# A change to a kernel

A Trainium2 kernel in raw Bass. Each change is traced through the code before it is run; then its result is given, and at the end why.

## The inputs

From the reference program:

~~~python
D_MODEL = 1024
BATCH = 1
SEQ = 512
DEPTH = 1
GRID_W = 64
N_Q_HEADS = 16
N_KV_HEADS = 4
HEAD_DIM = 64
ROPE_THETA = 10000.0
Q_BLOCK = 128
SSD_EXPAND = 2
D_INNER = SSD_EXPAND * D_MODEL
SSD_HEAD_DIM = 64
N_SSD_HEADS = D_INNER // SSD_HEAD_DIM
N_SSD_GROUPS = 4
D_STATE = 128
D_CONV = 5
CHUNK = 128
D_FF = 4 * D_MODEL
EPS = 1e-6
ATTN_Q_DIM = N_Q_HEADS * HEAD_DIM
ATTN_KV_DIM = N_KV_HEADS * HEAD_DIM
CONV_DIM = D_INNER + 2 * N_SSD_GROUPS * D_STATE
D_IN_PROJ = ATTN_Q_DIM + 2 * ATTN_KV_DIM + CONV_DIM + D_INNER + 2 * N_SSD_HEADS + 2 * D_MODEL
DEPTH_2 = 2
N_A = max(1, DEPTH_2 // 2)
N_B = DEPTH_2 - N_A
D_RNN = 1280
RNN_BLOCKS = 10
RNN_BW = D_RNN // RNN_BLOCKS
CONV_WIDTH = 4
LRU_C = 8.0
N_HEADS = 8
QK_NOPE = 128
QK_ROPE = 64
V_DIM = 128
KV_RANK = 256
Q_RANK = 384
ATTN_SCALE = (QK_NOPE + QK_ROPE) ** -0.5
_drawn_inputs = setup_inputs
def setup_inputs(seed=0):
    out = dict(first_inputs(seed))
    for name, value in second_inputs(seed + 1).items():
        if name != "x":
            out[name + "_2"] = value
    return out
def setup_inputs(seed=0):
    import zlib
    import numpy as np
    out = dict(_drawn_inputs(seed))
    spreads = {}
    factors = {'norm1_w': 8.0,
     'norm2_w': 5.822,
     'q_norm_w': 8.0,
     'k_norm_w': 8.0,
     'conv_b': 8.0,
     'ssd_D': 8.0,
     'ssd_norm_w': 8.0,
     'norm_a_2': 4.027,
     'b_rg_2': 8.0,
     'b_ig_2': 8.0,
     'norm_kv_2': 8.0,
     'kv_norm_2': 8.0,
     'norm_b_2': 8.0,
     'q_norm_2': 8.0,
     'final_norm_2': 2.839}
    for name, (base, spread) in spreads.items():
        noise = np.random.default_rng([zlib.crc32(name.encode()), seed]).standard_normal(out[name].shape)
        drawn = base * np.exp(spread * noise) if base else spread * noise
        out[name] = __import__('jax').numpy.asarray(drawn.astype(out[name].dtype))
    for name, factor in factors.items():
        out[name] = (out[name] * factor).astype(out[name].dtype)
    return out
~~~

## The kernel

This version passes the check below. Parts that the changes do not touch are left out, as marked.

~~~python
from contextlib import ExitStack
import concourse.bass as bass
from concourse import mybir
F32 = mybir.dt.float32
F32R = mybir.dt.float32r
BF16 = mybir.dt.bfloat16
ALU = mybir.AluOpType
ACT = mybir.ActivationFunctionType
AX = mybir.AxisListType.X
P = 128
D_MODEL, SEQ = 1024, 512
N_Q, N_KV, HD = 16, 4, 64
D_INNER, N_GROUPS, D_STATE, N_SSD = 2048, 4, 128, 32
D_FF = 4096
D_RNN, RNN_BLOCKS = 1280, 10
N_HEADS, QK_NOPE, QK_ROPE, V_DIM, KV_RANK, Q_RANK = 8, 128, 64, 128, 256, 384
EPS = 1e-6
# ... lines 18 to 23 stand in the diff
QT = N_Q * HD // P
Q_RING = 4
KVT = N_KV * HD // P
FQ = D_FF // D_MODEL
RT = D_RNN // P
# ... lines 29 to 34 left out
BPS = 4
SLAB = BPS * P
# ... lines 37 to 42 stand in the diff
PCOL, _n = {}, 0
for _name, _w in _PRM:
# ... lines 45 to 48 left out
QK = [(kind, t) for t in range(QT) for kind in ("k", "q") if kind == "q" or t < KVT]
# ... lines 50 to 53 left out
N_EARLY = 6
# ... lines 55 to 82 left out
    def tile(name, blocks, advance=True):
        nonlocal at
        tiles[name] = (len(tiles), at, blocks)
        if advance:
            at += blocks
            order.append((name, blocks))
# ... lines 89 to 98 left out
    tile(("B", 0), KT)
# ... lines 100 to 120 left out
        tile(("wo", m), KT)
    for f in range(FQ):
        for m in range(KT):
            tile(("m1", f, m), KT)
        for m in range(KT):
            tile(("m2", f, m), KT)
    for kind, n in RNN_STEPS:
# ... lines 128 to 136 left out
        tile(("ck", t), KT)
# ... lines 138 to 156 left out
        tile(("ob", m), KT)
    fill_slab()
    return tiles, order, at // BPS
TILES, ORDER, N_SLABS = plan()
# ... lines 161 to 181 left out
NORM_AT, STAT_AT, _n = {}, {}, 0
# ... lines 183 to 185 left out
TOKEN_NORMS = [name for name, _ in NORMS if name not in QK_AT]
ROOT_AT = {name: j for j, name in enumerate(TOKEN_NORMS)}
POOLED = {"ssd": PAIRS - 1, "n2": KT - 2, "na": KT - 1, "nkv": KT - 1, "fin": KT - 2}
POOL_AT, SUM_AT, SQ_USED, _p, _s = {}, {}, [], 0, 0
for _name, _w in NORMS:
    POOL_AT[_name] = _p
# ... lines 192 to 201 left out
    SUM_AT[_name] = _s
# ... lines 203 to 212 left out
def slab_of(name):
    return TILES[name][1] // BPS
# ... lines 215 to 228 left out
def build(nc, d):
    with ExitStack() as ctx:
# ... lines 231 to 241 left out
        raw = [sb(f"w_raw{b}", [P, SLAB]) for b in range(RAW_RING)]
        whi = [sb(f"w_hi{b}", [P, SLAB], F32R) for b in range(RING)]
        wlo = [sb(f"w_lo{b}", [P, SLAB], F32R) for b in range(RING)]
        xF = sb("x_stream", [P, KT, SEQ])
        aH, aL = sb("a_hi", [P, KT, SEQ], F32R), sb("a_lo", [P, KT, SEQ], F32R)
# ... lines 247 to 251 left out
        small = sb("small", [P, 320])
        t = [sb(f"tmp{i}", [P, SEQ]) for i in range(6)]
        sq = [sb(f"sq{i}", [P, SEQ]) for i in range(2)]
        sq_sum = sb("square_sum", [P, SEQ])
        std, rstd, rs_ssd = sb("std", [P, SEQ]), sb("rstd", [P, SEQ]), sb("rstd_ssd", [P, SEQ])
        roots = sb("roots_by_token", [P, NCH * len(TOKEN_NORMS)])
        ident, trif, trib, ones, blk64 = (cst[:, i * P:(i + 1) * P] for i in range(5))
# ... lines 259 to 262 left out
        modc, gain1, gain2 = small[:, 0:48], small[:, 48:56], small[:, 56:64]
        csl, cth, eps = small[:, 64:72], small[:, 72:80], small[:, 80:81]
        w05, cwh, hbr = small[:, 82:98], small[:, 98:242], small[:, 242:262]
        nsp, lt = small[:, 262:272], small[:, 272:312]
        nsp2 = lt[:, 0:RT]
# ... lines 268 to 273 stand in the diff
                csB = sb("cs_rows", [P, 4, SEQ])
                Ex = sb("C_decayed", [P, 4, SEQ])
                Dm = sb("M", [P, 4, SEQ])
# ... lines 277 to 282 left out
                R2 = 2 * N_SSD
                dtT, csT, aT, wS, decB, dtw = (sb(n, [P, NCH, R2]) for n in ("dt", "cs", "a", "dt_decay", "chunk_decay",
# ... lines 285 to 291 stand in the diff
                kHL = [sb(f"k_hi_over_lo{g}", [P, SEQ], F32R) for g in range(N_KV)]
# ... lines 293 to 300 left out
            with Arena():
                cH, cL = sb("c_hi", [P, KT, SEQ], F32R), sb("c_lo", [P, KT, SEQ], F32R)
# ... lines 303 to 330 left out
        bank = [ctx.enter_context(nc.psum_tensor(f"bank{i}", [P, SEQ], F32)) for i in range(8)]
        PST = CB = bank[2]
        XT, STF, STB, YP = bank[3:7]
        M, S, OP, DEN = bank[3:5], bank[5:7], bank[7], bank[4]
        ADA = bank[7]
# ... lines 336 to 340 left out
        HALF_SUMS, HALF_ROWS = (bank[2], bank[7]), (bank[2], bank[4])
# ... lines 342 to 346 left out
        w_in = [sem(f"slab_in{b}") for b in range(RAW_RING)]
        hi_done, lo_done = sem("slab_hi"), sem("slab_lo")
        gemm_done = sem("tile_done")
        evac = [sem(f"tile_evacuated{b}") for b in range(8)]
        v_step, a_step = sem("vector_step"), sem("scalar_step")
        vec_prep = sem("vector_prep")
# ... lines 353 to 357 left out
        sq_ready, stat_mm, std_ready, rstd_ready = sem("square"), sem("square_summed"), sem("std"), sem("rstd")
        rows_ready, rows_kept, qk_std, qk_inv = sem("rstd_rows"), sem("rstd_rows_kept"), sem("qk_std"), sem("qk_rstd")
        sq_added = sem("squares_added")
        nfull = sem("normed")
        hiA, hiB, hiC, hiY, hiK, hiX = (sem(f"hi_{n}") for n in "ABCYKX")
        rdyA, rdyB, rdyC, rdyY, rdyK, rdyX = (sem(f"ready_{n}") for n in "ABCYKX")
        dt_turned = sem("dt_turned")
        sp_x, sp_e = sem("softplus_arg"), sem("softplus_exp")
        a_ready, cs_done, cs_ev, tot_e, cs_sb, cs_dram = (sem(n) for n in ("dt_a", "cs_psum", "cs_tok", "decay_arg",
                                                                           "cs_rows_sb", "cs_rows_dram"))
        wdec, decb = sem("decay_state"), sem("decay_chunk")
        dt_floor, ln_ready, lncs_ready, raw_exp, exp_masked, x_kept = (sem(n) for n in (
# ... lines 370 to 397 left out
        def wait_tile(eng, name):
            eng.wait_ge(gemm_done, TILES[name][0] + 1)
        def wait_evac(eng, name):
            b, used = BANK_OF[name]
            eng.wait_ge(evac[b], used + 1)
        def gb(name):
            return bank[BANK_OF[name][0]]
        def inc_evac(ins, name):
            ins.then_inc(evac[BANK_OF[name][0]], 1)
        def by_token(norm):
            return roots[:, NCH * ROOT_AT[norm]:NCH * (ROOT_AT[norm] + 1)]
        def r32(ap):
# ... lines 410 to 417 stand in the diff
            for n, dst in (("prm", prm), ("cst", cst), ("cstb", cstb)):
                sp.dma_start(dst[:, :], d[n]).then_inc(s_in, 16)
            for half in range(2):
                k = slice(half * KT // 2, (half + 1) * KT // 2)
                sp.dma_start(xF[:, k, :], d["x"][:, k, :]).then_inc(s_x[half], 16)
            for p in range(KT):
                sp.dma_start(piece[p][:, :, :], d["ada"][p].rearrange("p (k n) -> p k n", k=2)).then_inc(ada_in[p], 16)
                if p == KT // 2:
                    sp.dma_start(raw[0][:, :], d["ws"][0]).then_inc(w_in[0], 16)
            for s in range(1, RAW_RING):
                sp.dma_start(raw[s][:, :], d["ws"][s]).then_inc(w_in[s], 16)
# ... lines 429 to 446 left out
        def _(pool):
            def fill_attention():
                parts = [(vv[:, :, :, HD:HD + 1], 1.0)]
# ... lines 450 to 453 left out
            def add_square(norm, k):
# ... lines 455 to 460 left out
                else:
                    pool.wait_ge(sq_added, step)
                    first = sq_sum
                nc.gpsimd.tensor_tensor(sq_sum[:, :], first[:, :], sq[n % 2][:, :], ALU.add).then_inc(sq_added, 1)
            squares = {}
# ... lines 466 to 481 left out
            heads = {}
            for h in range(N_HEADS):
                last = ("gh", h + 2) if h + 2 < N_HEADS else ("qn", min(h + 1, N_HEADS - 1))
# ... lines 485 to 500 left out
            masked_at = {}
            for i in range(PAIRS):
                masked_at.setdefault(slab_of(between(i)[0]) + AHEAD + 1, []).append(i)
# ... lines 504 to 516 stand in the diff
                for i in masked_at.get(s, ()):
                    mask_exponents(i)
                for norm, k in squares.get(s, ()):
# ... lines 520 to 522 left out
                if s == fill_at:
                    pool.wait_ge(lo_done, s)
# ... lines 525 to 527 left out
                if turns_of_ring > 1:
                    with pool.Fori(s, s + turns_of_ring * POOL_TURN, POOL_TURN) as s0:
                        for j in range(POOL_TURN):
# ... lines 531 to 537 stand in the diff
        def _(act):
            a = Steps(act, a_step)
            A = nc.scalar.activation
            state = {"hi": 0}
            def hi_upto(s):
                while state["hi"] <= min(s, N_SLABS - 1):
                    n = state["hi"]
                    act.wait_ge(w_in[n % RAW_RING], 16 * (n // RAW_RING + 1))
                    if n >= RING:
                        act.wait_ge(gemm_done, LAST_TILE.get(n - RING, 0) + 1)
                    A(whi[n % RING][:, :], raw[n % RAW_RING][:, :], ACT.Copy).then_inc(hi_done, 1)
                    state["hi"] += 1
# ... lines 550 to 558 left out
            def root(norm, scale):
                act.wait_ge(stat_mm, SUM_AT[norm])
                A(by_token(norm), PST[:, 0:NCH], ACT.Sqrt, bias=eps, scale=scale).then_inc(std_ready, 1)
# ... lines 562 to 603 left out
            def z_act(i):
                tile_in(("z", i))
                if i >= 2:
# ... lines 607 to 613 stand in the diff
            act.wait_ge(s_rates, 16)
            A(tbc[:, R2:2 * R2], tbc[:, R2:2 * R2], ACT.Exp).then_inc(sp_e, 1)
            act.wait_ge(lam_e, 1)
            A(lt[:, RT:2 * RT], lt[:, 0:RT], ACT.Exp).then_inc(lam_l, 1)
            def first_tap(name):
# ... lines 619 to 622 left out
                A(t[q % 2][:, :], gb(name)[:, :], ACT.Identity, scale=cwh[:, 2 * 24 + i:2 * 24 + i + 1],
                  bias=cwh[:, 5 * 24 + i:5 * 24 + i + 1]).then_inc(tap_done, 1)
            first_tap(("B", 0))
            first_tap(("C", 0))
            act.wait_ge(dt_floor, 1)
            A(lnT[:, :, :], lnT[:, :, :], ACT.Ln).then_inc(ln_ready, 1)
# ... lines 629 to 637 left out
            def load_cs(i):
                src = d["cs"].rearrange("(d h) n -> d h n", d=2)[:, 2 * i:2 * i + 2, :]
# ... lines 640 to 772 left out
            for m in range(KT):
# ... lines 774 to 785 left out
                A(cH[:, m, :], t[4 + m % 2][:, :], ACT.Copy, scale=0.5).then_inc(hiC, 1)
                hi_upto(slab_of(("gs" if m + 1 < N_EARLY else "ga", m + 1) if m + 1 < KT else ("wo", 0)) + AHEAD)
# ... lines 788 to 805 stand in the diff
                    tile_in(("m1", f, m))
# ... lines 807 to 809 left out
                    wait_evac(act, ("m1", f, m))
                    A(bH[:, m, :], t[2 + n % 2][:, :], ACT.Square).then_inc(hiB, 1)
                for m in range(KT):
                    hi_upto(slab_of(("m2", f, m)) + AHEAD)
                    if f == FQ - 1:
                        wait_evac(act, ("m2", f, m))
                        A(aH[:, m, :], xF[:, m, :], ACT.Copy, scale=col("na", m)).then_inc(hiA, 1)
# ... lines 817 to 820 left out
            def conv_first(n):
# ... lines 822 to 825 left out
                A(xacc[n % XB][:, :], gb(("xb", n))[:, :], ACT.Identity, scale=col("cw2", 3 * RT + n),
                  bias=col("cb2", n)).then_inc(c20, 1)
# ... lines 828 to 832 left out
            def gates(n):
# ... lines 834 to 842 left out
                inc_evac(A(t[4 + n % 2][:, :], gb(("ig", n))[:, :], ACT.Tanh, scale=0.5,
                           bias=hbr[:, RT + n:RT + n + 1]), ("ig", n))
# ... lines 845 to 1005 left out
        def _(pe):
            mm = nc.tensor.matmul
            def start(name):
                b, used = BANK_OF[name]
                if used:
                    pe.wait_ge(evac[b], used)
                elif b == 2:
                    pe.wait_ge(ck_x, CKT + CQT)
            def weights(name):
                _, at, blocks = TILES[name]
                for n in range(at, at + blocks):
                    if n == at or n % BPS == 0:
                        pe.wait_ge(lo_done, n // BPS + 1)
                    yield n // BPS % RING, (n % BPS) * P
            def split_mm(out, lh, ll, rh, rl, first, last):
                mm(out, lh, rh, start=first, stop=False)
                mm(out, lh, rl, start=False, stop=False)
                return mm(out, ll, rh, start=False, stop=last)
# ... lines 1024 to 1027 left out
            def feature_tile(name, hi, lo, ready=None, mid=None):
                start(name)
                blocks = TILES[name][2]
                for k, (b, o) in enumerate(weights(name)):
                    if ready:
                        made, n = ready(k) if callable(ready) else (ready[0], ready[1] + k + 1)
                        pe.wait_ge(rounded_of(made), n)
                        mm(gb(name)[:, :], whi[b][:, o:o + P], hi(k), start=(k == 0), stop=False)
                        mm(gb(name)[:, :], wlo[b][:, o:o + P], hi(k), start=False, stop=False)
                        pe.wait_ge(made, n)
                        ins = mm(gb(name)[:, :], whi[b][:, o:o + P], lo(k), start=False, stop=(k == blocks - 1))
                    else:
                        ins = split_mm(gb(name)[:, :], whi[b][:, o:o + P], wlo[b][:, o:o + P], hi(k), lo(k), k == 0,
                                       k == blocks - 1)
                    if mid and k == blocks // 2 - 1:
                        mid()
                ins.then_inc(gemm_done, 1)
            def tile_pair(names, hi, lo, ready):
                for name in names:
                    start(name)
                blocks = TILES[names[0]][2]
                for k, parts in enumerate(zip(*(weights(name) for name in names))):
                    made, n = ready(k)
                    pe.wait_ge(rounded_of(made), n)
                    for name, (b, o) in zip(names, parts):
                        mm(gb(name)[:, :], whi[b][:, o:o + P], hi(k), start=(k == 0), stop=False)
                        mm(gb(name)[:, :], wlo[b][:, o:o + P], hi(k), start=False, stop=False)
                    pe.wait_ge(made, n)
                    for name, (b, o) in zip(names, parts):
                        ins = mm(gb(name)[:, :], whi[b][:, o:o + P], lo(k), start=False, stop=(k == blocks - 1))
                        if k == blocks - 1:
                            ins.then_inc(gemm_done, 1)
            def in_a(k):
                return aH[:, k, :]
            def in_a_lo(k):
                return aL[:, k, :]
# ... lines 1064 to 1072 left out
            def stat(norm, k):
                n0, w = STAT_AT[norm]
                pooled = POOLED.get(norm, 0)
                if k < pooled:
                    return
                if pooled and k == pooled:
                    pe.wait_ge(sq_added, POOL_AT[norm] + pooled - 1)
                    sum_squares(sq_sum, True, False)
                pe.wait_ge(sq_ready, n0 + k + 1)
                sum_squares(sq[(n0 + k) % 2], k == 0, k == w - 1).then_inc(stat_mm, 1)
# ... lines 1083 to 1090 left out
            def rows(norm):
                pe.wait_ge(rstd_ready, ROOT_AT[norm] + 1)
                r = by_token(norm)
                for c in range(NCH):
                    ins = nc.tensor.transpose(PST[:, c * P:(c + 1) * P], r[:, c:c + 1].broadcast_to([P, P]), ident)
                ins.then_inc(rows_ready, 1)
            def keep_clock(out, count):
                for _ in range(count):
                    mm(out[:, 0:3 * P], identb, cstb[:, :], start=True, stop=True)
# ... lines 1100 to 1150 left out
            sum_squares(sq_sum, True, True).then_inc(stat_mm, 1)
# ... lines 1152 to 1159 left out
            keep_clock(gb(("dt",)), 3)
            dt_blocks = enumerate(weights(("dt",)))
            def dt_products(count):
# ... lines 1163 to 1170 stand in the diff
            turn_shift(0)
            keep_clock(gb(("dt",)), 4)
# ... lines 1173 to 1179 left out
            shift_part(3)
            dt_products(1)
# ... lines 1182 to 1189 stand in the diff
            pe.wait_ge(a_ready, 1)
            by_chunk = STB[:, 0:NCH * R2].rearrange("p (c r) -> p c r", c=NCH)
# ... lines 1192 to 1199 left out
            ins.then_inc(cs_done, 1)
            feature_tile(("xs", 0), in_a, in_a_lo)
            feature_tile(("z", 0), in_a, in_a_lo)
            pe.wait_ge(decb, 1)
# ... lines 1204 to 1361 left out
            for m in range(KT):
                if m >= N_EARLY:
                    feature_tile(("ga", m), in_a, in_a_lo)
                feature_tile(("gs", m), in_a, in_a_lo, mid=None if m else lambda: turn_pair(QT - 1))
                feature_tile(("wa", m), in_b, in_b_lo, (rdyB, PAIRS))
                if m == KT - 3:
# ... lines 1368 to 1391 stand in the diff
                    feature_tile(("m2", f, m), in_b, in_b_lo, (rdyB, 24 + KT * f))
                    if f == FQ - 1 and m:
                        stat("na", m - 1)
            for kind, n in RNN_STEPS:
                if kind == "gates":
# ... lines 1397 to 1404 stand in the diff
            def in_y(k):
# ... lines 1406 to 1410 left out
            for part in range(2):
                k0 = part * RNN_HALF
                for m in range(KT):
# ... lines 1414 to 1420 stand in the diff
            def latent_squares(i):
# ... lines 1422 to 1522 left out
            for h in range(N_HEADS):
# ... lines 1524 to 1538 left out
                    if c == 2 and h + 1 < N_HEADS:
                        row_of_max2(h + 1)
# ... lines 1541 to 1563 stand in the diff
                    pe.wait_ge(sq_added, POOL_AT["fin"] + KT - 3)
                    half_sums(sq_sum, half, True, False)
                pe.wait_ge(sq_ready, n0 + m + 1 + 2 * half)
                half_sums(sq[(n0 + m) % 2], half, False, m == KT - 1).then_inc(stat_mm, 1)
            def half_rows(half):
                pe.wait_ge(rstd_ready, ROOT_AT["fin"] + 1 + half)
                r = roots_of_half(half)
                for c in range(NCH // 2):
                    ins = nc.tensor.transpose(HALF_ROWS[half][:, c * P:(c + 1) * P], r[:, c:c + 1].broadcast_to([P, P]), ident)
# ... lines 1573 to 1583 stand in the diff
        def _(ve):
            v = Steps(ve, v_step)
            V = nc.vector
            ve.wait_ge(s_in, 48)
            v(V.memset(eps, EPS))
# ... lines 1589 to 1594 stand in the diff
            v(V.tensor_scalar(csl, cth, 0.5, 0.5, ALU.mult, ALU.add))
            v.settle()
            V.tensor_tensor(csl, csl, col("c", 0, KT), ALU.mult).then_inc(c_ready, 1)
            ve.wait_ge(c_ready, 1)
            def ada_add(p, into):
                k = p % KT
                src = piece2[p % 2]
                ve.wait_ge(ada2_in[p % 2], 16 * ((p - KT) // 2 + 1))
                if k == 0:
                    V.tensor_scalar(into[:, :], src[:, :], csl[:, 0:1], None, ALU.mult).then_inc(ada_acc, 1)
# ... lines 1605 to 1616 left out
            def inverse(norm):
                ve.wait_ge(std_ready, ROOT_AT[norm] + 1)
# ... lines 1619 to 1642 stand in the diff
                    .then_inc(rdy, 1)
            for k in range(1, KT):
                ve.wait_ge(sq_ready, k + 1)
# ... lines 1646 to 1754 left out
            conv_taps(("B", 0))
# ... lines 1756 to 1955 left out
            for m in range(KT):
# ... lines 1957 to 1971 left out
                V.tensor_tensor(out[:, :], out[:, :], xF[:, m, :], ALU.add).then_inc(mrg, 1)
                ve.wait_ge(hiC, m + 1)
                ve.wait_ge(mrg, m + 1)
                V.scalar_tensor_tensor(cL[:, m, :], out[:, :], 0.5, r32(cH[:, m, :]), ALU.mult, ALU.subtract)\
                    .then_inc(rdyC, 1)
                for p in (KT + 2 * m, KT + 2 * m + 1):
                    ada_add(p, acc2[p // KT - 1])
# ... lines 1979 to 1997 stand in the diff
                log1p(e, lt[:, 3 * RT:4 * RT], lt[:, 0:RT], lp, lp)
                v(V.scalar_tensor_tensor(e, col("lam", 0, RT), 0.0, lp, ALU.min, ALU.subtract))
# ... lines 2000 to 2002 left out
            for f in range(FQ):
                if f == 1:
                    recurrence_rates()
                for m in range(KT):
                    n = KT * f + m
                    wait_evac(ve, ("m1", f, m))
# ... lines 2009 to 2012 left out
                    V.tensor_tensor(bL[:, m, :], full[:, :], r32(bH[:, m, :]), ALU.subtract).then_inc(rdyB, 1)
                for m in range(KT):
                    name = ("m2", f, m)
                    wait_tile(ve, name)
# ... lines 2017 to 2025 stand in the diff
                wait_tile(ve, name)
# ... lines 2027 to 2121 left out
            for m in range(KT):
                if m < 2:
                    wait_evac(ve, ("oa", 0, m))
# ... lines 2125 to 2133 stand in the diff
                gain_low("nb", k, bL, bH, hiB, 24 + KT * FQ + KT, rdyB)
            v(V.memset(r32(krH[QK_ROPE:QK_ROPE + 1, :]), 1.0))
            def compress(norm, gain, n0, tiles, lo):
                def low(i):
                    ve.wait_ge(hiK, n0 + i + 1)
                    hi = (ckH if lo is ckL else cqH)[:, i, :]
                    V.tensor_tensor(lo[:, i, :], t[i % 2][:, :], r32(hi), ALU.subtract).then_inc(rdyK, 1)
                inverse(norm)
                wait_rows(norm)
                for i in range(tiles):
                    if i >= 2:
                        low(i - 2)
                        ve.wait_ge(rdyK, n0 + i - 1)
# ... lines 2147 to 2188 left out
                scale_tile(("ck", i), rstd_kv, lat_scaled)
# ... lines 2190 to 2204 left out
            def query_rope(h):
# ... lines 2206 to 2213 left out
                V.tensor_tensor(qrL[b][0:R, :], t[0][own, :], r32(qrHH[b][own, :]), ALU.subtract).then_inc(qr_ready, 1)
            def first_query_rope_low():
                ve.wait_ge(tap_done, FIRST_ROPE + 3)
                V.tensor_tensor(qrL[0][0:R, :], t[0][0:R, :], r32(qrHH[0][0:R, :]), ALU.subtract).then_inc(qr_ready, 1)
# ... lines 2218 to 2223 left out
            def gate2(h):
                ve.wait_ge(gh_th, h + 1)
# ... lines 2226 to 2235 stand in the diff
            query_low(0)
            first_query_rope_low()
# ... lines 2238 to 2277 left out
                V.scalar_tensor_tensor(xF[:, m, w], xF[:, m, w], col("fin", m), HALF_ROWS[half][:, 0:SEQ // 2], ALU.mult,
                                       ALU.mult).then_inc(fin_ready, 1)
# ... lines 2280 to 2292 left out
def kernel(x, c, w_ada, b_ada, norm1_w, norm2_w, w_in, q_norm_w, k_norm_w, conv_w, conv_b, A_log, dt_bias, ssd_D,
# ... lines 2294 to 2303 left out
    w_in, w_in_b, w_in_a = arr(w_in)[0], arr(w_in_b_2)[0], arr(w_in_a_2)[0]
# ... lines 2305 to 2312 left out
    o_B = o_xs + D_INNER
    o_C = o_B + N_GROUPS * D_STATE
    o_z = o_C + N_GROUPS * D_STATE
    o_dt = o_z + D_INNER
    o_ga = o_dt + 2 * N_SSD
    o_gs = o_ga + D_MODEL
    def cols(w, a, i=0, n=P):
        return w[:, a + n * i:a + n * (i + 1)]
    turn_order = np.arange(QK_ROPE).reshape(2, 2, HR // 2).transpose(1, 0, 2).ravel()
# ... lines 2322 to 2328 stand in the diff
            "ga": lambda: cols(w_in, o_ga, i), "gs": lambda: cols(w_in, o_gs, i), "wa": lambda: cols(w_wa, 0, i),
            "wo": lambda: cols(w_wo, 0, i), "m1": lambda: cols(w_m1, D_MODEL * i, name[2]),
            "m2": lambda: cols(w_m2[D_MODEL * i:D_MODEL * (i + 1)], 0, name[2]),
# ... lines 2332 to 2339 left out
    for name, blocks in ORDER:
# ... lines 2341 to 2362 left out
    half = HD // 2
# ... lines 2364 to 2385 left out
    d["cs"] = nc.dram_tensor("cs_scratch", (2 * N_SSD, SEQ), F32, kind="Internal").ap()
# ... lines 2387 to 2391 left out
~~~

## The check

Each version is built for the chip and then run in the instruction-level simulator with its race detector on. The run must end, and the outputs must be finite and agree with the reference within bounds. A version can fail by a data race, a semaphore race, a deadlock, NaN or inf, wrong values, a read of memory that it has not written, or a refusal by the build. The simulator fills memory that was never written with NaN and refuses most reads of bytes that still belong to an earlier tile. The race detector takes semaphore waits and drains, with what follows from them, as order. Queue order serves between TensorE's matmuls and transposes, except in the row-tile case below; on another engine it does not order a compute instruction's write after an earlier compute instruction's read, whatever the distance. It also counts as data races, when nothing orders them, two engines on one PSUM bank and 32-partition quadrant, reads included; two matmuls from different row tiles of one tiling mode into one bank and quadrant; and two Pool instructions in which different Q7 cores both read or both write the same 16 partitions, the cores being counted from each operand's start partition. A wait on an engine's compute instruction covers its earlier compute instructions. Most reads of SBUF or PSUM bytes last written under another tensor's name are refused, padding included.

## Change 1, to the kernel above

~~~diff
--- before.py
+++ after.py
@@ -18,6 +18,7 @@
 LRU_C = 8.0
 LOG_TERMS = 8
 KT = D_MODEL // P
+FOLDED = 2 * N_SSD
 NCH = SEQ // P
 PAIRS = D_INNER // P
 PPG = PAIRS // N_GROUPS
@@ -37,6 +38,7 @@
 RAW_RING, RING = 4, 7
 POOL_TURN = RAW_RING * RING
 AHEAD = RING - 1
+N2_AT, NA_AT, NKV_AT, HEADS_AT = KT, 3 * KT, 4 * KT, 5 * KT
 _PRM = [("norm1", KT), ("norm2", KT), ("qn", 1), ("kn", 1), ("cw", 5 * 24), ("cb", 24), ("ssdD", PAIRS),
         ("ssdn", PAIRS), ("na", KT), ("cw2", 4 * RT), ("cb2", RT), ("brg", RT), ("big", RT), ("lam", RT),
         ("nkv", KT), ("kvn", CKT), ("nb", KT), ("qn2", CQT), ("fin", KT), ("bada", 6 * KT), ("c", KT)]
@@ -268,6 +270,7 @@
         mx = [small[:, 312:316], small[:, 316:320]]
         with Arena():
             ga_early = sb("gates_early", [P, N_EARLY, SEQ])
+            fold = ga_early[:, N_EARLY - 1, 0:FOLDED]
             with Arena():
                 piece = [sb(f"ada_piece{b}", [P, 2, HALF_W]) for b in range(KT)]
             with Arena():
@@ -285,7 +288,7 @@
                                                                               "dt_work"))
                 dtx = sb("dt_work2", [P, NCH, R2])
                 lnT, lnCs = dtx, sb("log_dt_minus_cs", [P, NCH, R2])
-                dtF = Dm[0:R2, 1, :]
+                dtF = Dm[:, 1, :]
                 csF = Dm[0:R2, 0, :]
             with Arena():
                 rope1 = sb("rope1_table", [P, 2, SEQ])
@@ -410,8 +413,11 @@
             return ap.bitcast(F32)
         def token_half(half):
             return slice(half * SEQ // 2, (half + 1) * SEQ // 2)
-        def roots_of_half(half):
-            return by_token("fin")[:, half * NCH // 2:(half + 1) * NCH // 2]
+        def roots_of_half(half, norm="fin"):
+            return by_token(norm)[:, half * NCH // 2:(half + 1) * NCH // 2]
+        OPENED = 1
+        half_done, half_added, half_sq, half_summed = dt_turned, dt_floor, ln_ready, cs_done
+        half_root, half_inv, half_rows_in = decb, lncs_ready, tot_e
         block = ctx.enter_context(nc.Block())
         @block.sync
         def _(sp):
@@ -504,13 +510,20 @@
             turns = {}
             for name in QK:
                 turns.setdefault(slab_of(name) + RING + (QK_AT[name] <= KVT), []).append(name)
+            def fold_low(n):
+                b = n % RING
+                halves = [buf[:, :].rearrange("p (k two f) -> p k two f", two=2, f=FOLDED) for buf in (raw[n % RAW_RING], whi[b])]
+                pool.wait_ge(hi_done, n + 1)
+                nc.gpsimd.tensor_tensor(halves[1][:, :, 1, :], halves[0][:, :, 1, :], r32(halves[1][:, :, 0, :]), ALU.subtract)\
+                    .then_inc(lo_done, 1)
             def low(n, done):
                 b = n % RING
                 pool.wait_ge(hi_done, done)
                 nc.gpsimd.tensor_tensor(wlo[b][:, :], raw[n % RAW_RING][:, :], r32(whi[b][:, :]), ALU.subtract)\
                     .then_inc(lo_done, 1)
             fill_at = slab_of(("so", N_GROUPS - 1, KT - 1))
-            stops = sorted({0, fill_at, *turns, *squares, *heads, *masked_at, N_SLABS} - {n for n in (*turns, *squares) if n > N_SLABS})
+            folded = range(slab_of(("dt",)), slab_of(("dt",)) + KT // BPS)
+            stops = sorted({0, folded.stop, fill_at, *turns, *squares, *heads, *masked_at, N_SLABS} - {n for n in (*turns, *squares) if n > N_SLABS})
             for s, end in zip(stops, stops[1:]):
                 for name in turns.get(s, ()):
                     rotate(name)
@@ -531,7 +544,10 @@
                             low(s + j, s0 + (j + 1))
                     s += turns_of_ring * POOL_TURN
                 for n in range(s, end):
-                    low(n, n + 1)
+                    if n in folded:
+                        fold_low(n)
+                    else:
+                        low(n, n + 1)
             for norm, k in squares.get(N_SLABS, ()):
                 add_square(norm, k)
         @block.scalar
@@ -607,7 +623,7 @@
                     act.wait_ge(yz_ready, i - 1)
                 A(zth[i % 2], gb(("z", i))[:, :], ACT.Tanh, scale=0.5).then_inc(z_th, 1)
             wait_tile(act, ("dt",))
-            inc_evac(A(dtF, gb(("dt",))[0:R2, :], ACT.Copy), ("dt",))
+            inc_evac(A(dtF, gb(("dt",))[:, :], ACT.Copy), ("dt",))
             hi_upto(5)
             act.wait_ge(sp_x, 1)
             A(dtw[:, :, :], dtw[:, :, :], ACT.Exp).then_inc(sp_e, 1)
@@ -788,18 +804,44 @@
                 if m != N_EARLY - 1:
                     load_ahead_of(m + 1)
             act.dma_start(xF[:, :, :], d["x"]).then_inc(s_x2, 16)
-            for m in range(KT):
+            for m in range(KT - 2):
                 hi_upto(slab_of(("wo", m)) + AHEAD)
-                if m == KT - 1:
-                    A(small[:, 81:82], eps, ACT.Sqrt)
                 wait_evac(act, ("wo", m))
                 square("n2", m, xF[:, m, :])
                 if m == KT // 2 - 1:
                     keep_sums(2)
-            root("n2", 1.0 / D_MODEL)
-            for k in range(KT):
-                act.wait_ge(nfull, KT + k + 1)
-                A(aH[:, k, :], t[k % 2][:, :], ACT.Identity, bias=modc[:, 3 * KT + k:3 * KT + k + 1]).then_inc(hiA, 1)
+            A(small[:, 81:82], eps, ACT.Sqrt)
+            hi_upto(slab_of(("wo", KT - 2)) + AHEAD)
+            def square_half(m, half, signal):
+                w, n = token_half(half), STAT_AT["n2"][0] + m
+                A(sq[n % 2][:, w], xF[:, m, w], ACT.Square).then_inc(signal, 1)
+            def root_of_half(half, signal):
+                A(roots_of_half(half, "n2"), HALF_SUMS[half][:, 0:NCH // 2], ACT.Sqrt, bias=eps, scale=1.0 / D_MODEL)\
+                    .then_inc(signal, 1)
+            def round_half(j):
+                half, k = j // KT, j % KT
+                act.wait_ge(nfull, N2_AT + j + 1)
+                A(aH[:, k, token_half(half)], t[j % 2][:, 0:SEQ // 2], ACT.Identity, bias=modc[:, 3 * KT + k:3 * KT + k + 1])\
+                    .then_inc(hiA, 1)
+            n0 = STAT_AT["n2"][0]
+            for m in (KT - 2, KT - 1):
+                act.wait_ge(sq_added, SQ_USED[n0 + m - 2][1])
+                act.wait_ge(half_added, OPENED + m - (KT - 2) + 1)
+                square_half(m, 0, half_sq)
+            act.wait_ge(half_summed, OPENED + 1)
+            root_of_half(0, half_root)
+            wait_evac(act, ("wo", KT - 2))
+            square_half(KT - 2, 1, sq_ready)
+            for j in range(2 * KT):
+                if j == 3:
+                    wait_evac(act, ("wo", KT - 1))
+                    square_half(KT - 1, 1, sq_ready)
+                if j == 6:
+                    act.wait_ge(stat_mm, SUM_AT["n2"])
+                    root_of_half(1, std_ready)
+                round_half(j)
+                if j in (0, 3):
+                    hi_upto(slab_of(("wo", KT - 1)) + AHEAD - (j == 0))
             for f in range(FQ):
                 for m in range(KT):
                     n = KT * f + m
@@ -1163,8 +1205,8 @@
                 for _ in range(count):
                     k, (b, o) = next(dt_blocks)
                     pe.wait_ge(rdyA, k + 1)
-                    ins = split_mm(gb(("dt",))[:, :], whi[b][:, o:o + P], wlo[b][:, o:o + P], in_a(k), in_a_lo(k), k == 0,
-                                   k == KT - 1)
+                    mm(gb(("dt",))[:, :], whi[b][:, o:o + P], in_a(k), start=(k == 0), stop=False)
+                    ins = mm(gb(("dt",))[:, :], whi[b][:, o:o + P], in_a_lo(k), start=False, stop=(k == KT - 1))
                 return ins
             shift_part(0)
             keep_clock(gb(("dt",)), 3)
@@ -1182,8 +1224,9 @@
             turn_shift(3)
             dt_products(KT - 2).then_inc(gemm_done, 1)
             wait_evac(pe, ("dt",))
+            pe.wait_ge(vec_prep, 2)
             for c in range(NCH):
-                ins = nc.tensor.transpose(XT[:, c * R2:(c + 1) * R2], dtF[:, c * P:(c + 1) * P], ident[0:R2, 0:R2])
+                ins = mm(XT[:, c * R2:(c + 1) * R2], dtF[:, c * P:(c + 1) * P], fold, start=True, stop=True)
             ins.then_inc(dt_turned, 1)
             feature_tile(("B", 0), in_a, in_a_lo)
             feature_tile(("C", 0), in_a, in_a_lo)
@@ -1368,24 +1411,90 @@
                     pe.wait_ge(o_ev, N_Q)
                     mod_sums(acc2[0], 1)
             turn_sums(1)
-            for m in range(KT):
-                feature_tile(("wo", m), lambda k: cH[:, k, :], lambda k: cL[:, k, :], (rdyC, 0),
-                             mid=(lambda: stat("n2", KT - 2)) if m == KT - 1 else None)
+            def in_c(k):
+                return cH[:, k, :]
+            def in_c_lo(k):
+                return cL[:, k, :]
+            def half_tile(name, half, hi, lo, mid=None):
+                w, blocks = token_half(half), TILES[name][2]
+                for k, (b, o) in enumerate(weights(name)):
+                    ins = split_mm(gb(name)[:, w], whi[b][:, o:o + P], wlo[b][:, o:o + P], hi(k)[:, w], lo(k)[:, w],
+                                   k == 0, k == blocks - 1)
+                    if mid and k == blocks // 2 - 1:
+                        mid()
+                return ins
+            def half_sums(src, half, first, last):
+                for c in range(NCH // 2):
+                    t0 = half * SEQ // 2 + c * P
+                    ins = mm(HALF_SUMS[half][:, c:c + 1], src[:, t0:t0 + P], ones[:, 0:1], start=(first and c == 0),
+                             stop=(last and c == NCH // 2 - 1))
+                return ins
+            for m in range(KT - 2):
+                feature_tile(("wo", m), in_c, in_c_lo, (rdyC, 0))
                 if m == KT // 2 - 1:
                     mod_sums(acc2[1], 2)
                 if m == KT // 2:
                     turn_sums(2)
-                if 0 < m < KT - 1:
-                    stat("n2", m - 1)
+            before, last = ("wo", KT - 2), ("wo", KT - 1)
+            n2_sq = STAT_AT["n2"][0]
+            def n2_half_sums(half):
+                half_sums(sq_sum, half, True, False)
+                if half == 0:
+                    pe.wait_ge(half_sq, OPENED + 1)
+                    half_sums(sq[(n2_sq + KT - 2) % 2], 0, False, False)
+                else:
+                    pe.wait_ge(sq_ready, n2_sq + KT - 1)
+                    half_sums(sq[(n2_sq + KT - 2) % 2], 1, False, False).then_inc(stat_mm, 1)
+            def n2_last_sums(half):
+                if half == 0:
+                    pe.wait_ge(half_sq, OPENED + 2)
+                    half_sums(sq[(n2_sq + KT - 1) % 2], 0, False, True).then_inc(half_summed, 1)
+                else:
+                    pe.wait_ge(sq_ready, n2_sq + KT)
+                    half_sums(sq[(n2_sq + KT - 1) % 2], 1, False, True).then_inc(stat_mm, 1)
+            def n2_half_rows(half):
+                if half == 0:
+                    pe.wait_ge(half_inv, OPENED + 1)
+                else:
+                    pe.wait_ge(rstd_ready, ROOT_AT["n2"] + 1)
+                r = roots_of_half(half, "n2")
+                for c in range(NCH // 2):
+                    t0 = half * SEQ // 2 + c * P
+                    ins = nc.tensor.transpose(PST[:, t0:t0 + P], r[:, c:c + 1].broadcast_to([P, P]), ident)
+                ins.then_inc(rows_ready if half else half_rows_in, 1)
+            start(before)
+            pe.wait_ge(rdyC, KT)
+            half_tile(before, 0, in_c, in_c_lo).then_inc(half_done, 1)
+            start(last)
+            pe.wait_ge(sq_added, POOL_AT["n2"] + KT - 3)
             pe.wait_ge(mod_ready, 2)
-            keep_clock(ADA, 9)
-            stat("n2", KT - 1)
-            keep_clock(ADA, 4)
-            rows("n2")
-            keep_clock(ADA, 9)
+            half_tile(last, 0, in_c, in_c_lo, lambda: n2_half_sums(0)).then_inc(half_done, 1)
+            half_tile(before, 1, in_c, in_c_lo, lambda: n2_last_sums(0)).then_inc(gemm_done, 1)
+            n2_half_rows(0)
+            half_tile(last, 1, in_c, in_c_lo, lambda: n2_half_sums(1)).then_inc(gemm_done, 1)
+            def first_mlp_tiles():
+                names = (("m1", 0, 0), ("m1", 0, 1))
+                for name in names:
+                    start(name)
+                for half in range(2):
+                    w = token_half(half)
+                    for k, parts in enumerate(zip(*(weights(name) for name in names))):
+                        pe.wait_ge(hiA, N2_AT + half * KT + k + 1)
+                        for name, (b, o) in zip(names, parts):
+                            mm(gb(name)[:, w], whi[b][:, o:o + P], aH[:, k, w], start=(k == 0), stop=False)
+                            mm(gb(name)[:, w], wlo[b][:, o:o + P], aH[:, k, w], start=False, stop=False)
+                        pe.wait_ge(rdyA, N2_AT + half * KT + k + 1)
+                        for name, (b, o) in zip(names, parts):
+                            ins = mm(gb(name)[:, w], whi[b][:, o:o + P], aL[:, k, w], start=False, stop=(k == KT - 1))
+                            if half and k == KT - 1:
+                                ins.then_inc(gemm_done, 1)
+                        if half == 0 and k == 2:
+                            n2_last_sums(1)
+                        if half == 0 and k == 5:
+                            n2_half_rows(1)
             for f in range(FQ):
                 if f == 0:
-                    tile_pair((("m1", 0, 0), ("m1", 0, 1)), in_a, in_a_lo, lambda k: (rdyA, KT + k + 1))
+                    first_mlp_tiles()
                 for m in range(0 if f else 2, KT):
                     feature_tile(("m1", f, m), in_a, in_a_lo)
                 for m in range(KT):
@@ -1397,8 +1506,8 @@
                     for w in ("rg", "ig"):
                         feature_tile((w, n), lambda k: xH[n % XB][:, :], lambda k: xL[n % XB][:, :], (rdyX, n))
                 elif (kind, n) == ("xb", 0):
-                    pe.wait_ge(nfull, 2 * KT)
-                    feature_tile((kind, n), in_a, in_a_lo, (rdyA, 2 * KT), mid=lambda: stat("na", KT - 1))
+                    pe.wait_ge(nfull, NA_AT)
+                    feature_tile((kind, n), in_a, in_a_lo, (rdyA, NA_AT), mid=lambda: stat("na", KT - 1))
                     rows("na")
                 else:
                     feature_tile((kind, n), in_a, in_a_lo)
@@ -1414,7 +1523,7 @@
                     feature_tile(("oa", part, m), lambda k: in_y(k0 + k), lambda k: in_y_lo(k0 + k),
                                  lambda k: (rdyB, 24 + KT * FQ + k0 + k + 1) if k0 + k < KT else (rdyY, k0 + k - KT + 1))
             wait_evac(pe, ("oa", 0, 1))
-            feature_tile(("ck", 0), in_a, in_a_lo, (rdyA, 3 * KT), mid=lambda: stat("nkv", KT - 1))
+            feature_tile(("ck", 0), in_a, in_a_lo, (rdyA, NKV_AT), mid=lambda: stat("nkv", KT - 1))
             rows("nkv")
             feature_tile(("ck", 1), in_a, in_a_lo)
             feature_tile(("kr",), in_a, in_a_lo)
@@ -1541,23 +1650,9 @@
                 denominator(h)
                 if (h + 1) % VHEADS == 0 and h + 1 < N_HEADS:
                     values_tiles((h + 1) // VHEADS)
-            tile_pair((("ob", 0), ("ob", 1)), in_a, in_a_lo, lambda k: (rdyA, 4 * KT + k + 1))
+            tile_pair((("ob", 0), ("ob", 1)), in_a, in_a_lo, lambda k: (rdyA, HEADS_AT + k + 1))
             for m in range(2, KT - 2):
                 feature_tile(("ob", m), in_a, in_a_lo)
-            def half_tile(name, half, mid):
-                w, blocks = token_half(half), TILES[name][2]
-                for k, (b, o) in enumerate(weights(name)):
-                    ins = split_mm(gb(name)[:, w], whi[b][:, o:o + P], wlo[b][:, o:o + P], in_a(k)[:, w], in_a_lo(k)[:, w],
-                                   k == 0, k == blocks - 1)
-                    if k == blocks // 2 - 1:
-                        mid()
-                ins.then_inc(gemm_done, 1)
-            def half_sums(src, half, first, last):
-                for c in range(NCH // 2):
-                    t0 = half * SEQ // 2 + c * P
-                    ins = mm(HALF_SUMS[half][:, c:c + 1], src[:, t0:t0 + P], ones[:, 0:1], start=(first and c == 0),
-                             stop=(last and c == NCH // 2 - 1))
-                return ins
             def half_stat(half, m):
                 n0 = STAT_AT["fin"][0]
                 if m == KT - 2:
@@ -1573,11 +1668,11 @@
                 ins.then_inc(rows_ready, 1)
             for m in (KT - 2, KT - 1):
                 start(("ob", m))
-            half_tile(("ob", KT - 2), 0, lambda: None)
-            half_tile(("ob", KT - 1), 0, lambda: half_stat(0, KT - 2))
-            half_tile(("ob", KT - 2), 1, lambda: half_stat(0, KT - 1))
+            half_tile(("ob", KT - 2), 0, in_a, in_a_lo).then_inc(gemm_done, 1)
+            half_tile(("ob", KT - 1), 0, in_a, in_a_lo, lambda: half_stat(0, KT - 2)).then_inc(gemm_done, 1)
+            half_tile(("ob", KT - 2), 1, in_a, in_a_lo, lambda: half_stat(0, KT - 1)).then_inc(gemm_done, 1)
             half_rows(0)
-            half_tile(("ob", KT - 1), 1, lambda: half_stat(1, KT - 2))
+            half_tile(("ob", KT - 1), 1, in_a, in_a_lo, lambda: half_stat(1, KT - 2)).then_inc(gemm_done, 1)
             half_stat(1, KT - 1)
             half_rows(1)
         @block.vector
@@ -1589,6 +1684,7 @@
             v(V.tensor_scalar(cwh, prm[:, PCOL["cw"][0]:PCOL["cw"][0] + 6 * 24], 0.5, None, ALU.mult))
             v(V.tensor_scalar(w05, col("ssdn", 0, PAIRS), 0.5, None, ALU.mult))
             V.tensor_scalar(hbr, prm[:, PCOL["brg"][0]:PCOL["brg"][0] + 2 * RT], 0.5, None, ALU.mult).then_inc(vec_prep, 1)
+            V.tensor_tensor(fold, ident[:, 0:FOLDED], ident[:, FOLDED:P], ALU.add).then_inc(vec_prep, 1)
             V.scalar_tensor_tensor(lt[:, 0:RT], col("lam", 0, RT), -1.0, col("lam", 0, RT), ALU.mult, ALU.min)\
                 .then_inc(lam_e, 1)
             ve.wait_ge(c_th, 1)
@@ -1619,24 +1715,6 @@
                 V.reciprocal(by_token(norm), by_token(norm)).then_inc(rstd_ready, 1)
             def wait_rows(norm):
                 ve.wait_ge(rows_ready, ROOT_AT[norm] + 1)
-            def norm_split(n0, gain, hi, lo, hi_sem, hi0, rdy, shift=None):
-                def low(k):
-                    ve.wait_ge(hi_sem, hi0 + k + 1)
-                    if shift is None:
-                        ins = V.tensor_tensor(lo[:, k, :], t[k % 2][:, :], r32(hi[:, k, :]), ALU.subtract)
-                    else:
-                        ins = V.scalar_tensor_tensor(lo[:, k, :], t[k % 2][:, :], shift(k), r32(hi[:, k, :]), ALU.add,
-                                                     ALU.subtract)
-                    ins.then_inc(rdy, 1)
-                for k in range(KT):
-                    if k >= 2:
-                        low(k - 2)
-                        ve.wait_ge(rdy, hi0 + k - 1)
-                    V.scalar_tensor_tensor(t[k % 2][:, :], xF[:, k, :], gain(k), PST[:, :], ALU.mult, ALU.mult)\
-                        .then_inc(nfull, 1)
-                low(KT - 2)
-                low(KT - 1)
-                ve.wait_ge(rdy, hi0 + KT)
             def gain_low(norm, k, lo, hi, hi_sem, hi0, rdy):
                 ve.wait_ge(hi_sem, hi0 + k + 1)
                 V.scalar_tensor_tensor(lo[:, k, :], xF[:, k, :], col(norm, k), r32(hi[:, k, :]), ALU.mult, ALU.subtract)\
@@ -1979,19 +2057,49 @@
                 if m == KT - 1:
                     ada_finish(1)
             ve.wait_ge(s_x2, 16)
-            for m in range(KT):
-                name = ("wo", m)
-                wait_tile(ve, name)
-                inc_evac(V.scalar_tensor_tensor(xF[:, m, :], gb(name)[:, :], modc[:, 2 * KT + m:2 * KT + m + 1],
-                                                xF[:, m, :], ALU.mult, ALU.add), name)
+            def add_output(m, w=slice(0, SEQ)):
+                return V.scalar_tensor_tensor(xF[:, m, w], gb(("wo", m))[:, w], modc[:, 2 * KT + m:2 * KT + m + 1], xF[:, m, w],
+                                              ALU.mult, ALU.add)
+            for m in range(KT - 2):
+                wait_tile(ve, ("wo", m))
+                inc_evac(add_output(m), ("wo", m))
                 if m == KT // 2:
                     ada_finish(2)
                     v(V.scalar_tensor_tensor(gain2, modc[:, 4 * KT:5 * KT], 1.0, col("norm2", 0, KT), ALU.add, ALU.mult))
             v.settle()
-            inverse("n2")
-            wait_rows("n2")
-            norm_split(KT, lambda k: gain2[:, k:k + 1], aH, aL, hiA, KT, rdyA,
-                       lambda k: modc[:, 3 * KT + k:3 * KT + k + 1])
+            for m in (KT - 2, KT - 1):
+                ve.wait_ge(half_done, OPENED + m - (KT - 2) + 1)
+                add_output(m, token_half(0)).then_inc(half_added, 1)
+            ve.wait_ge(half_root, OPENED + 1)
+            V.reciprocal(roots_of_half(0, "n2"), roots_of_half(0, "n2")).then_inc(half_inv, 1)
+            def add_last_half(m):
+                wait_tile(ve, ("wo", m))
+                inc_evac(add_output(m, token_half(1)), ("wo", m))
+            def low_half(j):
+                half, k = j // KT, j % KT
+                ve.wait_ge(hiA, N2_AT + j + 1)
+                V.scalar_tensor_tensor(aL[:, k, token_half(half)], t[j % 2][:, 0:SEQ // 2], modc[:, 3 * KT + k:3 * KT + k + 1],
+                                       r32(aH[:, k, token_half(half)]), ALU.add, ALU.subtract).then_inc(rdyA, 1)
+            add_last_half(KT - 2)
+            ve.wait_ge(half_rows_in, OPENED + 1)
+            for j in range(2 * KT):
+                half, k = j // KT, j % KT
+                w = token_half(half)
+                if j >= 2:
+                    low_half(j - 2)
+                    ve.wait_ge(rdyA, N2_AT + j - 1)
+                if j == 3:
+                    add_last_half(KT - 1)
+                if j == 6:
+                    ve.wait_ge(std_ready, ROOT_AT["n2"] + 1)
+                    V.reciprocal(roots_of_half(1, "n2"), roots_of_half(1, "n2")).then_inc(rstd_ready, 1)
+                if j == KT:
+                    wait_rows("n2")
+                V.scalar_tensor_tensor(t[j % 2][:, 0:SEQ // 2], xF[:, k, w], gain2[:, k:k + 1], PST[:, w], ALU.mult, ALU.mult)\
+                    .then_inc(nfull, 1)
+            for j in (2 * KT - 2, 2 * KT - 1):
+                low_half(j)
+            ve.wait_ge(rdyA, NA_AT)
             def recurrence_rates():
                 ve.wait_ge(lam_l, 1)
                 e, lp = lt[:, RT:2 * RT], lt[:, 2 * RT:3 * RT]
@@ -2017,9 +2125,9 @@
                     inc_evac(V.scalar_tensor_tensor(xF[:, m, :], gb(name)[:, :], modc[:, 5 * KT + m:5 * KT + m + 1],
                                                     xF[:, m, :], ALU.mult, ALU.add), name)
                     if f == FQ - 1 and m:
-                        gain_low("na", m - 1, aL, aH, hiA, 2 * KT, rdyA)
-            gain_low("na", KT - 1, aL, aH, hiA, 2 * KT, rdyA)
-            ve.wait_ge(rdyA, 3 * KT)
+                        gain_low("na", m - 1, aL, aH, hiA, NA_AT, rdyA)
+            gain_low("na", KT - 1, aL, aH, hiA, NA_AT, rdyA)
+            ve.wait_ge(rdyA, NKV_AT)
             inverse("na")
             def scale_tile(name, inv, done):
                 ve.wait_ge(rows_kept, 2 if inv is rstd else 3)
@@ -2125,9 +2233,9 @@
                 add_to_stream(("oa", 1, m), m)
                 if m:
                     wait_evac(ve, ("oa", 1, m - 1))
-                    gain_low("nkv", m - 1, aL, aH, hiA, 3 * KT, rdyA)
+                    gain_low("nkv", m - 1, aL, aH, hiA, NKV_AT, rdyA)
             wait_evac(ve, ("oa", 1, KT - 1))
-            gain_low("nkv", KT - 1, aL, aH, hiA, 3 * KT, rdyA)
+            gain_low("nkv", KT - 1, aL, aH, hiA, NKV_AT, rdyA)
             for k in range(KT):
                 if k == 3:
                     inverse("nkv")
@@ -2226,10 +2334,10 @@
                 inc_evac(V.scalar_tensor_tensor(G[h % 3][:, :], G[h % 3][:, :], 1.0, gb(("gh", h))[:, :], ALU.add,
                                                 ALU.mult), ("gh", h))
             def split_head(h):
-                ve.wait_ge(hiA, 4 * KT + h + 1)
+                ve.wait_ge(hiA, HEADS_AT + h + 1)
                 V.scalar_tensor_tensor(aL[:, h, :], t[2][:, :], 0.5, r32(aH[:, h, :]), ALU.mult, ALU.subtract)\
                     .then_inc(rdyA, 1)
-                ve.wait_ge(rdyA, 4 * KT + h + 1)
+                ve.wait_ge(rdyA, HEADS_AT + h + 1)
             key_low(0)
             scale_tile(("gh", 0), rstd_kv, gh_scaled)
             rope_queries(0)
@@ -2322,7 +2430,7 @@
     def matrix(name):
         kind, i = name[0], name[1] if len(name) > 1 else 0
         return {
-            "dt": lambda: np.pad(cols(w_in, o_dt, 0, 2 * N_SSD), ((0, 0), (0, P - 2 * N_SSD))), "B": lambda: cols(w_in, o_B, i),
+            "dt": lambda: np.tile(cols(w_in, o_dt, 0, 2 * N_SSD), (1, P // FOLDED)), "B": lambda: cols(w_in, o_B, i),
             "C": lambda: cols(w_in, o_C, i), "xs": lambda: cols(w_in, o_xs, i), "z": lambda: cols(w_in, o_z, i),
             "so": lambda: cols(w_so[PPG * P * i:PPG * P * (i + 1)], 0, name[2]),
             "k": lambda: cols(w_in, o_k, i), "v": lambda: cols(w_in, o_v, 0, N_KV * HD), "q": lambda: cols(w_in, 0, i),
~~~

### Trace

1. The hunks, in diff order.
- `FOLDED` = 64, and offsets `N2_AT`=8, `NA_AT`=24, `NKV_AT`=32, `HEADS_AT`=40.
- `fold` is a view of `ga_early` slot 5, columns 0:64. `dtF` widens to 128 partitions of `Dm[:,1,:]`.
- `roots_of_half` takes a norm. Seven old semaphores get new names, with `OPENED`=1.
- Pool gets `fold_low` for the two dt slabs, and a new stop.
- ACT evacuates all rows of dt. The last two n2 squares, the roots and the rounding go by half.
- PE: dt takes two matmuls per block and `fold` replaces the transpose. wo 6 and 7 are computed in halves, with sums in banks 2 and 7 and rows in `PST` (bank 2). `first_mlp_tiles` is new, and offsets are renumbered.
- The ob tail reuses the moved `half_tile` and `half_sums`.
- Vector: `fold` is written, `norm_split` goes, and the half loop over `j` comes in with new offsets.
- Host: dt weights are tiled twice instead of padded.

2. Is the dt folding right? Each dt block holds the 64 columns twice. ACT rounds both copies into `whi`. `fold_low` replaces the second copy by `raw - whi(first)`, after `hi_done, n + 1`, and increments `lo_done` once per slab as before. The two matmuls give hi·(aH+aL) in rows 0:64 and lo·(aH+aL) in rows 64:128. The matmul with `fold` forms row r plus row r+64, output [128,64] per chunk. The Trainium skill states a matmul as lhsT.T @ rhs, which gives exactly this. `wlo` is not read for these slabs. The values hold.

3. Is `fold` written in time and left alone? Vector waits `s_in, 48`, then writes it and raises `vec_prep` to 2; PE waits `vec_prep, 2`. The later gate in slot 5 is the same tensor name and needs a ga tile that PE completes after the fold matmul. The writing line is left out, but its data comes through that tile. The partitions 64:127 of `Dm` row 1 are written whole by the evacuation before PE reads them.

4. Are the renamed semaphores at 1? `dt_turned`, `ln_ready` and `cs_done` show one increment each. The increments of `decb`, `tot_e`, `lncs_ready` and `dt_floor` stand in lines left out, so the count cannot be formed there. The printed waits for `dt_floor` and `decb` ask for 1, which is consistent.

5. Counts over n2. `sq_ready`: six from `square`, two from `square_half(...,1,sq_ready)`, total 8. `stat_mm`: one in `n2_half_sums(1)`, one in `n2_last_sums(1)`, total 2, as the two former `stat` calls (k=6 and 7) gave. `sq_added` is awaited at `POOL_AT + 5`, equal to pooled − 1. `hiA`, `rdyA` and `nfull` rise by 16, from 8 to 24 = `NA_AT`. These agree.

6. Do the split wo tiles collide with Vector reads in their own banks? Vector reads wo6's first half after `half_done` 2. PE writes wo6's second half only after `n2_half_sums(0)`, which waits `half_sq` 2. ACT raises that after `half_added` 2, which is Vector's completed read. For wo7, `n2_last_sums(0)` waits `half_sq` 3, hence `half_added` 3, before `half_tile(last, 1)`. Both banks are ordered.

7. Does bank 2 hold between the sums and row set 0? The sums sit in columns 0:2; ACT roots them, Vector takes the reciprocal and raises `half_inv`, and PE waits `half_inv, OPENED + 1` before transposing into columns 0:256. This is closed. Bank 7 is written after `pe.wait_ge(mod_ready, 2)`, which was also the line before the former `keep_clock(ADA, 9)`.

8. Can the three loops stall? Vector at j=3 waits wo7, which needs `sq_ready` from ACT's `square_half(KT - 2, 1, ...)`, issued before ACT's loop. ACT at j=6 waits the second sums, which PE issues at half 0, k=2, after `rdyA` 11; that is `low_half(2)`, run at Vector's j=4. Vector at j=6 waits `std_ready`, given by ACT at j=6 before `round_half(6)`. Vector at j=8 waits `rows_ready`; PE gives it at k=5, needing `rdyA` 14 from `low_half(5)` at j=7. `hi_upto` at j=0 and j=3 asks only for wo6's completion. No cycle.

9. Is bank 2 free when row set 1 is written? Vector's line is `V.scalar_tensor_tensor(t[j % 2][:, 0:SEQ // 2], xF[:, k, w], gain2[:, k:k + 1], PST[:, w], ...)`; for j=0..7 it reads `PST[:, 0:256]`. PE's line is `if half == 0 and k == 5: n2_half_rows(1)`, writing `PST[:, 256:512]` on all 128 partitions. The columns are disjoint, but the bank and quadrants are the same. The Trainium skill says a different address in the same bank and quadrant still collides, and the check counts it.

10. What orders them? Before these transposes PE waits `hiA` 14, `rdyA` N2_AT+0+5+1 = 14, and `rstd_ready`. `rdyA` 14 is the increment of `low_half(5)`, which Vector runs at the top of j=7 (`low_half(j - 2)`). `rstd_ready` comes from j=6. So the reads for j=0..6 are covered. The j=7 read of `PST[:, 0:256]` stands after `low_half(5)` and `ve.wait_ge(rdyA, N2_AT + 6)` in the Vector queue. Its only signal is `nfull` 16, which PE does not await there, nor does `hiA` 14 imply it, being ACT's j=5. Two or four matmuls of delay on PE are not a wait. Vector's `wait_rows("n2")` comes at j=8, after this read. Nothing orders the j=7 read against the transposes in bank 2.

11. Remaining places, briefly. The renumbered `na`, `nkv` and `ob` waits start at 24, 32 and 40, consistent with eight increments each. The ob tail gives one `gemm_done` per `half_tile` call as before.

12. The fault met first should be the unordered pair on bank 2: Vector's j=7 read of row set 0 and PE's `n2_half_rows(1)`. It stands on every schedule as a missing order. The unseen counts of step 4 weigh less. The forecast is a data race by PSUM bank conflict.

Verdict before the run: it fails with a data race (chance of passing: 8 in 100).

### Result

The version failed with a data race.

~~~text
PsumBankConflict: PSUM bank conflict (core 0): PE WRITE(bank2) and the earlier DVE READ(bank2) both use PSUM bank 2, partitions 0-31, and nothing orders them: the earlier instruction is DVE instruction #831 and engine PE is only synchronized with DVE instructions through #830.
Prior Instruction I-16853 : DVE TensorScalarPtr wait:S[ready_A]>=14 out=[dt.float32@tmp1_set:[[512, 128], [1, 256]]] in=[dt.float32@x_stream_set+3584:[[4096, 128], [1, 256]], dt.float32@small_set+63:[[320, 128], [1, 1]], dt.float32@bank2_set:[[512, 128], [1, 256]]] op0=AluOpType.mult reverse0=False op1=AluOpType.mult reverse1=False apply_transpose=False is_tensor_scalar_addr=False is_scalar_tensor_tensor=True is_tensor_tensor_scan=False negate_second_output=False  update:S[normed]++1
Current Instruction I-9954 :  PE Matmult wait:S[rstd]>=3 out=[dt.float32@bank2_set+256:[[512, 128], [1, 128]]] in=[dt.float32@consts_set:[[640, 128], [1, 128]], dt.float32@roots_by_token_set+10:[[32, 128], [0, 128]]] start_tensor_calc=True stop_tensor_calc=True is_transpose=True tile_size=(128, 128) tile_position=(0, 0) 
~~~

## Trying a fix

Steps 9 and 10 found this fault. DVE #831 is the j=7 read of bank 2, columns 0:256, after `ready_A` 14; PE writes from column 256, synchronized through #830. A repair must make PE await that read's own increment, `normed` 16. The ob tail already separates its row banks.

~~~diff
--- before.py
+++ after.py
@@ -1458,4 +1458,5 @@
                 else:
                     pe.wait_ge(rstd_ready, ROOT_AT["n2"] + 1)
+                    pe.wait_ge(nfull, N2_AT + KT)
                 r = roots_of_half(half, "n2")
                 for c in range(NCH // 2):
~~~

`nfull` reaches 16 only with Vector's j=7 read, so all eight reads of row set 0 precede the transposes. No cycle arises: j=7 needs ACT's j=5 and the sums PE issued at k=2. The next `nfull` increment, at j=8, follows `wait_rows("n2")`, so it cannot race with the wait. What remains is a hidden second fault: bank assignments and the earlier counts of the renamed semaphores rest partly on left-out lines. Chance of passing: 83 in 100.

The patched version passed the check.

The pass confirms that the added wait closes the pair, and that no second fault was behind it in the simulator; the patched version was not run on a chip. It cures the fault: `normed` 16 is the increment of the j=7 read itself. The try's "must" is too strong: `rdyA` 15, which `low_half(6)` raises at j=8 before `wait_rows("n2")`, also comes after that read and would order it, and a bank of its own for row set 1 would remove the pair. It gives up the overlap of PE's second row set, and of the k=6 matmuls on `aH` queued behind it, with that read. The renamed semaphores and halves stay.

## Why change 1 failed

The rule that decides the case is in the message and on the Trainium skill's PSUM page alike: bank and 32-partition quadrant count, not columns. A wait covers the compute instruction that raised the count and the earlier compute instructions on that engine, not a read issued after it.

Before the change one `rows("n2")` wrote all of `PST`, and `norm_split` began reading only after `wait_rows("n2")`, so no transpose of this norm could meet a read.

A run on a chip would go wrong if the two overlapped in time: the page reports `PSUM_COLLISION` and mostly wrong data in colliding reads, disjoint columns included. Whether they overlap there is not run.

The trace in hindsight. The forecast was right, and by the real cause. Steps 9 and 10 decided it, and both hold. Recounted: 8+7−1 = 14 for Vector's own wait, 8+5+1 = 14 for PE's, and `nfull` 8+8 = 16 after j=7. Step 3 rested partly on the left-out gate line, and step 4 on left-out increments of `decb`, `tot_e`, `lncs_ready` and `dt_floor`. The patched version keeps the dt folding, the renamed semaphores with `OPENED` = 1 and the three interlocked loops, so the check settles those doubts in the simulator; on a chip they are not run.

To carry over. When two engines use one PSUM bank and 32-partition quadrant, as with a tile split by columns into halves, check that the wait before the later access covers the other engine's last earlier access there, since a semaphore raised just before that access does not, and disjoint columns do not help.
